# A change to a kernel

A Trainium2 kernel in raw Bass. Each change is traced through the code before it is run; then its result is given, and at the end why.

## The inputs

From the reference program:

~~~python
D_MODEL = 1024
BATCH = 1
SEQ = 512
DEPTH = 1
DEC_BATCH = 8
DEC_SEQ = 4
PAST_LEN = 4096
PAGE_SIZE = 128
RWKV_HEADS = 8
RWKV_HEAD_DIM = 64
RWKV_WIDTH = RWKV_HEADS * RWKV_HEAD_DIM
LORA_W = 64
LORA_A = 64
LORA_V = 32
LORA_G = 128
RWKV_SPLITS = (RWKV_WIDTH, 2 * RWKV_WIDTH, 3 * RWKV_WIDTH, 3 * RWKV_WIDTH + LORA_W, 3 * RWKV_WIDTH + LORA_W + LORA_A)
RWKV_COLS = 3 * RWKV_WIDTH + LORA_W + LORA_A + LORA_G
GN_EPS = RWKV_HEAD_DIM * 1e-5
CONV_WIDTH = 31
CONV_CH = 512
CONV_BUF = CONV_WIDTH - 1
N_MEM = 256
MEM_HEADS = 4
MEM_HEAD_DIM = 128
MEM_WIDTH = MEM_HEADS * MEM_HEAD_DIM
N_BRANCH = 3
OFF_GLU = RWKV_COLS
OFF_Q = OFF_GLU + 2 * CONV_CH
OFF_GATE = OFF_Q + MEM_WIDTH
IN_COLS = OFF_GATE + N_BRANCH * D_MODEL
N_EXPERTS = 128
TOP_K = 8
D_EXPERT = 256
D_SHARED = 256
ROUTED_SCALE = 2.5
MOE_BLOCK = 64
LN_EPS = 1e-5
ALPHA = (2 * DEPTH) ** 0.25
BETA = (8 * DEPTH) ** -0.25
kernel_name = 'rwkv7_conformer_memattn_moe_deepnorm_step'
~~~

The reference program's inputs, by name, type and shape:

~~~text
x_prompt: float32 [1, 512, 1024]
x_sample: float32 [8, 4, 1024]
state_wkv: float32 [1, 8, 8, 64, 64]
state_shift: float32 [1, 8, 1024]
state_conv: float32 [1, 8, 30, 512]
cache_mem_k: float32 [1, 8, 256, 4, 128]
cache_mem_v: float32 [1, 8, 256, 4, 128]
mem_prompt: float32 [1, 256, 1024]
w_in: float32 [1, 1024, 6400]
w_in_vmix: float32 [0, 1024, 32]
mu_shift: float32 [1, 1792]
mu_vmix: float32 [0, 32]
w0: float32 [1, 512]
w_up: float32 [1, 64, 512]
a0: float32 [1, 512]
a_up: float32 [1, 64, 512]
v0: float32 [0, 512]
v_up: float32 [0, 32, 512]
g_up: float32 [1, 128, 512]
k_k: float32 [1, 512]
k_a: float32 [1, 512]
r_k: float32 [1, 8, 64]
lnx_g: float32 [1, 512]
lnx_b: float32 [1, 512]
w_o_a: float32 [1, 512, 1024]
conv_w: float32 [1, 31, 512]
conv_b: float32 [1, 512]
cn_g: float32 [1, 512]
cn_b: float32 [1, 512]
w_o_b: float32 [1, 512, 1024]
w_mem_kv: float32 [1, 1024, 1024]
w_o_c: float32 [1, 512, 1024]
w_out: float32 [1, 1024, 1024]
ln1_g: float32 [1, 1024]
ln1_b: float32 [1, 1024]
ln2_g: float32 [1, 1024]
ln2_b: float32 [1, 1024]
w_router: float32 [1, 1024, 128]
b_router: float32 [1, 128]
w_e1: float32 [1, 128, 1024, 256]
w_e3: float32 [1, 128, 1024, 256]
w_e2: float32 [1, 128, 256, 1024]
w_s1: float32 [1, 1024, 256]
w_s3: float32 [1, 1024, 256]
w_s2: float32 [1, 256, 1024]
~~~

## The kernel

This version passes the check below. Parts that the changes do not touch are left out, as marked.

~~~python
from contextlib import ExitStack
import concourse.bass as bass
from concourse import mybir
F32 = mybir.dt.float32
BF16 = mybir.dt.bfloat16
U32 = mybir.dt.uint32
I32 = mybir.dt.int32
ALU = mybir.AluOpType
ACT = mybir.ActivationFunctionType
AX = mybir.AxisListType
ds = bass.ds
P = 128
# ... lines 13 to 19 left out
W = 512
# ... lines 21 to 33 left out
NE, TOPK, DE = 128, 8, 256
# ... lines 35 to 39 left out
SLOTS = 64
FAR = 8192.0
TILES = [(i * P, P) for i in range(SEQ // P)] + [(SEQ, NS)]
NTT = len(TILES)
# ... lines 44 to 94 left out
        self.arena = self.sb("arena", [P, ARENA])
# ... lines 96 to 113 left out
    def sem(self, name):
        name = REUSED.get(name, name)
        if name not in self.sems:
            self.sems[name] = self.nc.alloc_semaphore(name=name)
        return self.sems[name]
# ... lines 119 to 133 left out
def load_programs(m, io):
# ... lines 135 to 138 left out
    sem = m.sem
    def sync(sp):
        sp.dma_start(m.at(O_WBUF, 2, KD, P)[:, 0], io["w_in"][OFF_GLU // P]).then_inc(sem("w_in_loaded_0"), 16)
        for g in range(X_PARTS):
            ks = slice(g * KD // X_PARTS, (g + 1) * KD // X_PARTS)
# ... lines 144 to 149 left out
    def gpsimd(pool):
# ... lines 151 to 154 left out
        spread = m.at(O_SPREAD, P)
        pool.memset(spread, 0.0)
# ... lines 157 to 188 left out
        for j in range(KW):
            for h in range(2):
                cols = spread[:, h * HD:(h + 1) * HD]
# ... lines 192 to 198 left out
        for _ in range(4):
            pool.sem_inc(sem("constants_ready"), 1)
# ... lines 201 to 241 left out
O_LORA = O_BKEY
# ... lines 243 to 246 left out
O_SPREAD = O_SMALL + 32
# ... lines 248 to 264 left out
def piece(q, first, every, count):
    i, rest = divmod(q - first, every)
    return i if rest == 0 and 0 <= i < count else None
def front_programs(m, io):
# ... lines 269 to 287 left out
    up, down, before = m.at(O_UP, KW, SEQ), m.at(O_DOWN, KW, SEQ), cum
    squares, norm, restart = m.at(O_SQUARES, KW, NT), m.at(O_NORM, NT), m.at(O_RESTART, SEQ)
    w_wa, w_g, spread = m.at(O_LORA, W), m.at(O_LORA + W, W), m.at(O_SPREAD, P)
# ... lines 291 to 296 left out
    sem = m.sem
# ... lines 298 to 367 left out
    def gpsimd(pool):
# ... lines 369 to 375 left out
        for h in range(2):
            r = slice(h * HD, (h + 1) * HD)
# ... lines 378 to 383 left out
    def tensor(pe):
# ... lines 385 to 500 left out
        def prepare(q):
            for g, (at, bank) in enumerate(LORA_AT):
                if at == q:
                    j, r = g // 2, slice(64 * (g % 2), 64 * (g % 2) + 64)
# ... lines 505 to 545 left out
            for j, (at, bank) in enumerate(SPREAD_AT):
                if at == q:
# ... lines 548 to 554 left out
                    for h, (a, b) in enumerate(halves):
                        mm = pe.matmul(m.ps[bank + h][:, 0:HALF], spread[32 * j:32 * j + 32, :],
# ... lines 557 to 588 left out
    def scalar(act):
        act.sem_inc(s_free, 2)
        def copy_tiles(first, tile, count, func):
            with act.Fori(0, count // 2) as i:
                for u in range(2):
                    act.wait_ge(s_mm, 2 * i + first + u + 1)
# ... lines 595 to 597 left out
                    act.wait_ge(s_ev, 2 * i + first + u + 1)
                    act.sem_inc(s_free, 1)
# ... lines 600 to 610 left out
        def copy_half(q):
# ... lines 612 to 617 left out
            act.activation(proj[:, t, 1 + a:1 + b], m.ps[h][:, 0:HALF], ACT.Copy, scale=one_mu[:, t - T_RW:t - T_RW + 1])\
               .then_inc(s_hev, 1)
        def attend(q):
            b = piece(q, 1, 3, BS)
            if b is not None:
                act.wait_ge(sem("sample_maxima"), b + 1)
                act.activation(sprob[:, b % 2, :], sample_half(b), ACT.Exp, bias=sstat[:, 0, b:b + 1], scale=SCALE,
# ... lines 625 to 631 left out
            if b is not None:
                act.wait_ge(sem("sample_att"), b + 1)
                act.wait_ge(sem("sprob_ready"), b + 1)
                act.activation(srows[:, b, :], sample_half(b)[:, 0:P], ACT.Copy, scale=sstat[:, 3, b:b + 1])\
                   .then_inc(sem("sample_att_copied"), 1)
            h = piece(q, 3, 6, MH)
            if h is not None:
                act.wait_ge(sem("maxima"), h + 1)
                for i in range(4):
                    last = act.activation(probs[:, i, :], m.ps[4 + i // 2][:, (i % 2) * NM:(i % 2 + 1) * NM], ACT.Exp,
                                          bias=stats[:, i:i + 1], scale=SCALE, accum_out=stats[:, 8 + i:9 + i])
# ... lines 643 to 652 left out
        def prepare(q):
# ... lines 654 to 680 left out
            if q == N_STEP - 3:
# ... lines 682 to 684 left out
                act.activation(up, cum[:, :, 0:SEQ], ACT.Exp, scale=RATE)
                act.activation(down, cum[:, :, 0:SEQ], ACT.Exp, scale=-RATE)
            if q == N_STEP - 1:
                act.wait_ge(s_lerp, N_STEP - 2)
                act.activation(decay_s, rate[:, :, SEQ:NT], ACT.Exp, scale=-RATE).then_inc(sem("sample_decay"), 1)
            if q == N_STEP - 2:
                act.wait_ge(sem("rates_before"), 1)
                act.drain()
                act.activation(before[:, :, 0:SEQ], rate[:, :, 0:SEQ], ACT.Exp, scale=-RATE).then_inc(sem("decays_ready"), 1)
# ... lines 694 to 708 left out
    def vector(dve):
# ... lines 710 to 793 left out
        def prepare(q):
# ... lines 795 to 823 left out
            if q == SCAN_AT + KW:
                dve.tensor_tensor(rate[:, :, 0:SEQ], cum[:, :, 0:SEQ], rate[:, :, 0:SEQ], ALU.subtract)\
# ... lines 826 to 870 left out
def wkv_programs(m, io):
# ... lines 872 to 875 left out
    up, down, before = m.at(O_UP, KW, SEQ), m.at(O_DOWN, KW, SEQ), m.at(O_BEFORE, KW, NT)
# ... lines 877 to 894 left out
    heads = [slice(h * HD, (h + 1) * HD) for h in range(2)]
    sem = m.sem
# ... lines 897 to 926 left out
    def gpsimd(pool):
# ... lines 928 to 936 left out
        def sample_step(t):
# ... lines 938 to 940 left out
            for g in range(4 - VECTOR_ROWS):
                rows = slice(8 * g, 8 * g + 8)
# ... lines 943 to 952 left out
                pool.tensor_tensor(s, s, stmp[:], ALU.subtract)
# ... lines 954 to 968 left out
        pool.sem_inc(sem("sample_values_placed"), 1)
        for t in range(TS):
            sample_step(t)
            pool.drain()
            pool.sem_inc(sem("sample_steps_done"), 1)
# ... lines 974 to 1096 left out
    def scalar(act):
        def values(n):
            act.activation(vvec[n % 2], val[:, :, n * CH:(n + 1) * CH], ACT.Copy).then_inc(s_v, 1)
        def level(n, lv):
            blocks = slice(0, 3, 2 if lv == LEVELS - 2 else 1)
# ... lines 1102 to 1106 left out
        act.sem_inc(s_yc, 1)
        values(0)
        values(1)
        for n in range(-1, NCH):
            more = n + 1 < NCH
            if n >= 0:
                act.wait_ge(s_u, n + 1)
                act.activation(rhs, b_rhs, ACT.Copy, scale=-1.0).then_inc(s_un, 1)
# ... lines 1115 to 1131 left out
    def vector(dve):
        def vectors(n):
            cols, u = slice(n * CH, (n + 1) * CH), n % 2
# ... lines 1135 to 1146 left out
        def first_inverse(n):
            for g in range(G):
                dve.tensor_tensor(grown[1][:, 2 * g:2 * g + 2, 0, :], one, xs[n % 2][:, 2 * g:2 * g + 2, 1, :], ALU.subtract)                   .then_inc(s_ma, 1)
# ... lines 1150 to 1161 left out
        dve.sem_inc(s_sd, 1)
# ... lines 1163 to 1206 left out
def merge_programs(m, io):
# ... lines 1208 to 1220 left out
    sem = m.sem
# ... lines 1222 to 1224 left out
    I = KD // 2
    halves = [slice(h * HALF, (h + 1) * HALF) for h in range(2)]
    prompt = [slice(h * SEQ // 2, (h + 1) * SEQ // 2) for h in range(2)]
# ... lines 1228 to 1233 left out
    def sync(sp):
# ... lines 1235 to 1259 left out
        sp.dma_start(m.at(O_WR, KD, NE), io["w_router"][0].rearrange("(k p) n -> p k n", p=P)).then_inc(sem("router_loaded"), 16)
        sp.dma_start(m.at(O_BR, NE), io["b_router"][0:1, :].to_broadcast([P, NE])).then_inc(sem("router_bias_loaded"), 16)
# ... lines 1262 to 1342 left out
    def scalar(act):
# ... lines 1344 to 1350 left out
        def sums(i, u):
# ... lines 1352 to 1356 left out
            for h in range(2):
                j = 2 * u + h
                if i == 0:
                    last = act.activation(cdev[:, halves[h]], sum_bank(u, h)[:, 0:HALF], ACT.Copy, scale=-1.0 / W)
                elif i == 1:
                    last = act.activation(means[:, j, 0:SEQ], sum_bank(u, h)[:, :], ACT.Copy, scale=-1.0 / HD)
                elif i == 2:
                    last = act.activation(cdev[:, halves[h]], sum_bank(u, h)[:, 0:HALF], ACT.Sqrt, scale=1.0 / W, bias=m.eps[:, 1:2])
                else:
                    last = act.activation(ysq[:, j, 0:SEQ], sum_bank(u, h)[:, :], ACT.Sqrt, scale=1.0 / HD, bias=m.eps[:, 0:1])
# ... lines 1367 to 1373 left out
        for j in range(KW):
            last = act.activation(conv[:, j, :], conv[:, j, :], ACT.Silu, scale=m.vec[:, V_CG + j:V_CG + j + 1],
                                  bias=m.vec[:, V_CBB + j:V_CBB + j + 1])
        last.then_inc(sem("conv_ready"), 1)
        for i in range(I):
            for u in range(2):
                if (i, u) == (3, 0):
                    act.wait_ge(sem("sample_sums"), 1)
                    act.activation(sdev, sample_bank(u), ACT.Copy, scale=-1.0 / HD).then_inc(sem("sample_means"), 1)
                if (i, u) == (3, 1):
                    act.wait_ge(sem("sample_sums"), 2)
                    act.activation(sdev, sample_bank(u), ACT.Sqrt, scale=1.0 / HD, bias=m.eps[:, 0:1])\
# ... lines 1386 to 1390 left out
    def vector(dve):
        def step(x, i, u):
# ... lines 1393 to 1401 left out
            dve.sem_inc(s_free, 1)
# ... lines 1403 to 1420 left out
        def sample_step(t):
# ... lines 1422 to 1425 left out
            for g in range(4 - VECTOR_ROWS, 4):
                rows = slice(8 * g, 8 * g + 8)
# ... lines 1428 to 1435 left out
                dve.tensor_tensor(s, s, vtmp[:], ALU.subtract)
# ... lines 1437 to 1445 left out
        dve.sem_inc(s_free, 2)
# ... lines 1447 to 1472 left out
        for i in range(I):
            for u in range(2):
# ... lines 1475 to 1485 left out
                if (i, u) == (3, 1):
# ... lines 1487 to 1491 left out
                    for j in range(KW):
                        finish(j, slice(SEQ, NT))
# ... lines 1494 to 1499 left out
                else:
                    finish(i, slice(0, SEQ))
        dve.sem_inc(sem("rwkv_ready"), 1)
# ... lines 1503 to 1513 left out
O_BR = O_WR + D
O_MSTAT = O_BR + NE
O_SCORE = O_MSTAT + 64
O_WEXP = (O_TOP, O_TOP + WEXP, 0, WEXP)
AHEAD = 2
NEP = NE + 2 * AHEAD
O_PLACE = O_SCORE + NTT * NE
O_HT = O_MERGED + KD * NT
O_INFO = O_HT + KD * NT
O_LN = O_INFO + NTT * NEP * 3
assert O_PLACE + NTT * NEP <= O_MERGED and O_LN + 2 * D <= O_TOP
# ... lines 1525 to 1528 left out
O_REST = O_PLACE + NTT * NEP
O_PICK = O_REST + NTT * NE
assert O_PICK + 3 * NE <= O_MERGED
O_SMALLS = O_LN + 2 * D
assert O_SMALLS + 8 * NTT + 32 <= O_TOP
O_OH = O_TOP + 2 * WEXP
# ... lines 1535 to 1540 left out
O_XTE = O_XG + 2 * D
# ... lines 1542 to 1557 left out
SUMMED = 2
# ... lines 1559 to 1561 left out
BASE_DONE = 17 + 2 * (NTT - SUMMED)
# ... lines 1563 to 1568 left out
NP = NE // 2
EARLY_GROUPS = ((0, 0, 3), (0, 1, 2))
O_TOKEN = O_REST + NTT * 8
O_SPREADH = O_TOKEN + SUMMED * P
assert O_SPREADH + SUMMED * P <= O_MERGED
# ... lines 1574 to 1578 left out
def mix_programs(m, io):
    merged, hT = m.at(O_MERGED, KD, NT), m.at(O_HT, KD, NT)
    wout, xr, z = m.at(O_WOUT, KD, D), m.at(O_XROWS, 2, D), m.at(O_LNZ, 2, D)
    lnp, junk, wr = m.at(O_LN, 2, D), m.at(O_JUNK, D), m.at(O_WR, KD, NE)
# ... lines 1583 to 1585 left out
    stats, score = m.at(O_MSTAT, NTT, 8), m.at(O_SCORE, NTT, NE)
    place, info, bias = m.at(O_PLACE, NTT, NEP), m.at(O_INFO, NTT * NEP * 3), m.at(O_BR, NE)
    info = info.bitcast(BF16).rearrange("p (a e x) -> p a e x", a=NTT, e=NEP)
    picked, counts, rest = m.at(O_OH, NTT, NE), m.at(O_OH + NTT * NE, NTT, NE), m.at(O_REST, NTT, NE)
    sel, rank, gated = (m.at(O_PICK + x * NE, NE) for x in range(3))
    top8, small = m.at(O_SMALLS, NTT, 8), m.at(O_SMALLS + 8 * NTT, 32)
    xg, yg = m.at(O_XG, 2, D), m.at(O_YG, 2, D)
    xt, onehot = m.at(O_XTE, 2, KD, P), m.at(O_OH, 2 * NTT * SLOTS).bitcast(BF16)
    onehot = onehot.rearrange("p (v a e s) -> p v a e s", v=2, a=NTT, e=2)
    hid, sil, hidT, found = m.at(O_HE, DE), m.at(O_SE, DE), m.at(O_HTE, 2, P), m.at(O_GATES, 4, 3)
    token, spread = m.at(O_TOKEN, SUMMED * P), m.at(O_SPREADH, SUMMED * P).bitcast(BF16)
    spread = spread.rearrange("p (v t n) -> p v t n", v=2, t=SUMMED)
    parts, left, lnp2 = m.at(O_PARTS, 3 * D // 2).bitcast(BF16), m.at(O_LEFT, 512), m.at(O_LN2, 2, D)
    parts = parts.rearrange("p (x d) -> p x d", x=3)
    s_part = [m.sem(f"output_parts_{h}") for h in range(2)]
# ... lines 1601 to 1603 left out
    sem = m.sem
# ... lines 1605 to 1609 left out
    s_oh, s_slot, s_idx = sem("one_hot_ready"), sem("slots_found"), sem("slot_indices_ready")
    s_in = [sem(f"rows_gathered_{v}") for v in range(2)]
    s_out = [sem(f"rows_scattered_{v}") for v in range(2)]
    s_t, s_xt = sem("pair_rows_turned"), sem("pair_rows_copied")
    s_gu, s_sil, s_hid = sem("pair_products"), sem("pair_silu"), sem("pair_hidden")
    s_ht, s_hc, s_y = sem("hidden_turned"), sem("hidden_copied"), sem("pair_output")
    s_yv, s_ya, s_y1 = sem("output_scaled_vector"), sem("output_scaled_scalar"), sem("pair_output_right")
    s_w1 = [[sem(f"expert_{name}_{v}") for name in ("gate", "up")] for v in range(2)]
    s_gate = sem("pair_gate_products")
    s_w2 = [sem(f"expert_w2_{v}") for v in range(2)]
    s_rounds, s_read = sem("rounds_known"), sem("slot_pieces_read")
    pieces = m.at(O_PIECES, 6)
    res, w2s, spart = m.at(O_RES, NTT, D), m.at(O_W2S, 2, D), m.at(O_SPART, PART)
    alpha = m.at(O_ALPHA, P)
    fold32, fold64 = m.at(O_FOLD32, BS * TS), m.at(O_FOLD64, HD)
    fstats, fjunk = m.at(O_CSTAT, NTT, 8), m.at(O_CJUNK, D)
    s_bp, s_base = sem("base_product"), sem("base_copied")
    s_low = [sem(f"low_ranks_loaded_{i}") for i in range(NTT - 1)]
    s_mid = [sem(f"middle_ranks_loaded_{i}") for i in range(NTT - 1)]
    s_high = [sem(f"high_ranks_loaded_{i}") for i in range(NTT - 1)]
    s_all, s_fsum, s_fmean, s_fsq = (
        sem("ranks_added"), sem("final_sums"), sem("final_mean"), sem("final_squares"))
    s_fvar, s_fdev, s_y_out = sem("final_variance"), sem("final_deviation"), sem("final_rows")
    S = SLOTS
    p_slot, p_turn, p_gu, p_y = m.ps[0], m.ps[1], m.ps[2], m.ps[3]
    p_ht = p_slot[:, 8:8 + 2 * P]
    def z_bank(i, h):
        n = TILES[i][1]
        at = HD * h if n <= HD else 0
        return m.ps[2 * (i % 2) + h][at:at + n, :]
    def final_bank(i, h):
        return m.ps[(4, 6, 0, 2, 4)[i] + h]
    def rounds(eng):
        eng.wait_ge(s_rounds, 1)
        return eng.value_load(m.rounds[0:1, 0:1], min_val=1, max_val=MAX_ROUNDS)
    def sync(sp):
        sp.wait_ge(sem("x_again_1"), 16)
        for e in (2, 3):
            prefetch_expert(sp, m, io, e)
        for i, (c0, n) in enumerate(TILES):
            if i == NTT - 1:
                sp.wait_ge(s_z, NTT)
                for e in (0, 1):
                    prefetch_expert(sp, m, io, e)
            sp.wait_ge(s_h, i + 1)
            if i < NTT - 1:
# ... lines 1656 to 1661 stand in the diff
            sp.wait_ge(s_gate, NP * r + done + 1)
            for t in range(2):
                load_w1(sp, m, io, e + t, 2 * v + t, 0, s_w1[v][0])
            sp.wait_ge(s_gu, NP * r + done + 1)
            for t in range(2):
                load_w1(sp, m, io, e + t, 2 * v + t, 1, s_w1[v][1])
            sp.wait_ge(s_y1, NP * r + done + 1)
            for t in range(2):
                load_w2(sp, m, io, e + t, 2 * v + t, s_w2[v])
        with sp.Fori(0, count) as r:
            with sp.Fori(0, NP // 2 - 1) as i:
                for v in range(2):
                    load(r, 2 * i + v, v, 4 * i + 4 + 2 * v)
            with sp.If(r < count - 1):
                for v in range(2):
                    load(r, NP - 2 + v, v, 2 * v)
        routed = io["routed_rows"].rearrange("(t k) d -> t k d", k=TOPK)
        def ranks(i, place, first, n, s):
            for a in range(2):
                t0 = TILES[i][0] + a * HD
                sp.dma_start(m.arena[:, place[i][a]:place[i][a] + n // 2 * D],
                             routed[t0:t0 + HD, first:first + n, :].rearrange("t (x k) d -> t x (k d)", x=2)).then_inc(s[i], 16)
        sp.wait_ge(s_base, BASE_DONE)
        for x, name in enumerate(("ln2_g", "ln2_b")):
            sp.dma_start(lnp2[:, x, :], io[name][0:1, :].to_broadcast([P, D])).then_inc(sem("ln2_loaded"), 16)
        sp.wait_ge(s_out[1], (16 * NP // 2) * count)
        ranks(2, O_LOW, 0, 4, s_low)
        sp.wait_ge(s_xt, 2 * NP * count)
        ranks(3, O_LOW, 0, 4, s_low)
        sp.wait_ge(s_out[0], (16 * NP // 2) * count + 16)
        for i in (2, 3):
            ranks(i, O_MID, 4, 2, s_mid)
        sp.wait_ge(s_out[1], (16 * NP // 2) * count + 16)
        for i in (2, 3):
            ranks(i, O_HIGH, 6, 2, s_high)
        sp.dma_start(spart, io["routed_rows"][SEQ * TOPK:NT * TOPK].rearrange("(b y k) d -> y b (k d)", b=BS, k=2)[4:4 * SB])\
          .then_inc(sem("sample_ranks_loaded"), 16)
        for g, i in enumerate(LAST):
            c0, n = TILES[i]
            sp.wait_ge(s_y_out, g + 1)
            if i < NTT - 1:
                sp.dma_start(io["out_y_p"][0, c0:c0 + n, :], res[:, i, :]).then_inc(sem("outputs_written"), 16)
            else:
                sp.dma_start(io["out_y_s"].rearrange("b t d -> (b t) d"), res[0:BS * TS, i, :])\
                  .then_inc(sem("outputs_written"), 16)
        sp.wait_ge(sem("outputs_written"), 16 * OUT_ALL)
    def gpsimd(pool):
        pool.memset(score[:, NTT - 1, :], 1.0).then_inc(sem("score_zeroed"), 1)
        for x, name in enumerate(("ln1_g", "ln1_b")):
            pool.dma_start(lnp[:, x, :], io[name][0:1, :].to_broadcast([P, D]))\
                .then_inc(sem("ln1_loaded"), 16)
        pool.wait_ge(sem("tile_merged"), KD)
        for i, (c0, n) in enumerate(TILES):
            if i >= 2:
                pool.wait_ge(s_mean, i - 1)
            pool.dma_start(xr[0:n, i % 2, :], io["x_rows"][c0:c0 + n, :]).then_inc(sem(f"x_again_{i}"), 16)
        pool.wait_ge(s_mean, NTT)
# ... lines 1719 to 1736 stand in the diff
        pool.wait_ge(sem("h_rows_out_1"), 32)
        def gather(g, v, w):
            pool.wait_ge(s_idx, g + 2)
            pool.wait_ge(s_t, 2 * g + 2)
            pool.sem_inc(sem("gathers_begun"), 1)
            pool.indirect_dma_start(xg[:, v, :], None, io["h_rows"][:, :],
                                    bass.IndirectOffsetOnAxis(ap=m.index[:, w, 0:1], axis=0),
                                    bounds_check=NT - 1, oob_is_err=False).then_inc(s_in[v], 16)
        pool.sem_inc(s_t, 4)
        for n in range(AHEAD):
            gather(n, n, n)
        count = rounds(pool)
        with pool.Fori(0, count) as r:
            with pool.Fori(0, NP // 4) as i:
                for u in range(4):
                    n = 4 * i + u
                    gather(NP * r + n + AHEAD, u % 2, (u + AHEAD) % 4)
                    pool.wait_ge(s_yv, NP * r + n + 2)
                    pool.wait_ge(s_ya, NP * r + n + 2)
                    pool.sem_inc(sem("scatters_begun"), 1)
                    pool.indirect_dma_start(io["routed_rows"][:, :],
                                            bass.IndirectOffsetOnAxis(ap=m.index[:, u, 1:2], axis=0),
                                            yg[:, u % 2, :], None,
                                            bounds_check=NT * TOPK - 1, oob_is_err=False).then_inc(s_out[u % 2], 16)
    def tensor(pe):
        def product(i, ks):
            c0, n = TILES[i]
            if i >= 2 and ks[0] == 0:
                pe.wait_ge(s_mean, i - 1)
            for k in ks:
                if i == 0:
                    pe.wait_ge(sem("tile_merged"), k + 1)
                for h in range(2):
                    mm = pe.matmul(z_bank(i, h), merged[:, k, c0:c0 + n], wout[:, k, h * 512:(h + 1) * 512],
                                   start=(k == 0), stop=(k == KD - 1))
            if ks[-1] == KD - 1:
                mm.then_inc(s_z, 1)
        def turn_h(i):
            c0, n = TILES[i]
            pe.wait_ge(s_h, i + 1)
            if i >= 1:
                pe.wait_ge(s_hc0, i)
            for k in range(KD):
                mm = pe.transpose(m.ps[4 + k // 4][:, (k % 4) * n:(k % 4 + 1) * n], z[0:n, i % 2, k * P:(k + 1) * P],
                                  m.ident[0:n, 0:n])
            mm.then_inc(s_ht0, 1)
        def route(i):
            c0, n = TILES[i]
            pe.wait_ge(s_hc0, i + 1)
            if i >= 2:
                pe.wait_ge(s_rc, i - 1)
            for k in range(KD):
                mm = pe.matmul(m.ps[6 + i % 2][0:n, 0:NE], hT[:, k, c0:c0 + n], wr[:, k, :], start=(k == 0), stop=(k == KD - 1))
            mm.then_inc(s_rt, 1)
        def shared_half(x, j, first, base, bank):
            for k in range(KD):
                mm = pe.matmul(m.ps[bank][:, x * THIRD:(x + 1) * THIRD], ws[x][:, k, j * P:(j + 1) * P],
                               m.arena[:, ds(first + (base + k * NT), THIRD)], start=(k == 0), stop=(k == KD - 1))
            return mm
        def shared(x, g):
            j, third, bank = EARLY_GROUPS[g]
            mm = shared_half(x, j, third * THIRD, O_HT, bank)
            if x == 1:
                mm.then_inc(s_sh, 1)
        def shared_late(i):
            j, x = (0, 2) if i == 0 else (1, i - 1)
            pe.wait_ge(s_sa, 2 + i)
            pe.wait_ge(s_xt, 2 * 8 * (i + 1) + 2)
            shared_half(0, j, x * THIRD, O_HT, 1)
            shared_half(1, j, x * THIRD, O_HT, 1).then_inc(s_sh, 1)
        def shared_rows(t, h):
            for j in range(2):
                pe.matmul(final_bank(t, h)[:, :], sact[:, j, t * P:(t + 1) * P], w2s[:, j, h * 512:(h + 1) * 512],
                          start=False, stop=False)
            for k in range(4):
                mm = pe.matmul(final_bank(t, h)[:, k * P:(k + 1) * P], hT[:, 4 * h + k, t * P:(t + 1) * P], alpha,
                               start=False, stop=False)
            mm.then_inc(s_bp, 1)
        def base(t, h):
            n, cols = RES_ROWS[t], slice(t * P, (t + 1) * P)
            pe.wait_ge(s_base, 17 + 2 * (t - SUMMED))
            done = 36 + 4 * t
            if h == 0:
                pe.wait_ge(s_xt, 2 * done + 2)
            else:
                pe.wait_ge(s_yv, done + 1)
                pe.wait_ge(s_ya, done + 1)
            bank = m.ps[(1, 3)[h]]
            for j in range(2):
                pe.matmul(bank[0:n, :], sact[:, j, cols] if n == P else ssam[:, j, :], w2s[:, j, h * 512:(h + 1) * 512],
                          start=(j == 0), stop=False)
            for k in range(4):
# ... lines 1829 to 1838 stand in the diff
            for h in range(2):
                for k in range(n):
                    for a in range(2):
                        part = m.at(place[i][a], n * D)
                        mm = pe.matmul(final_bank(i, h)[a * HD:(a + 1) * HD, :], fold64,
                                       part[:, k * D + h * 512:k * D + (h + 1) * 512],
                                       start=False, stop=(place is O_HIGH))
            return mm
        def summed(i):
            n = RES_ROWS[i]
            for h in range(2):
                pe.matmul(final_bank(i, h)[0:n, :], m.ident[0:n, 0:n], res[0:n, i, h * 512:(h + 1) * 512], start=True, stop=False)
        def find_slots(g, n, v):
            pe.wait_ge(s_oh, g + 1)
            pe.wait_ge(s_read, g + 1)
            for i in range(NTT):
                mm = pe.matmul(p_slot[:, 0:12], onehot[:, v, i].rearrange("p e s -> p (e s)"),
                               info[:, i, ds(2 * n, 2), :].rearrange("p e x -> p (e x)"), start=(i == 0), stop=(i == NTT - 1))
            mm.then_inc(s_slot, 1)
        def turn(v, x):
            for c in range(4 * x, 4 * x + 4):
                mm = pe.transpose(p_turn[:, (c % 4) * P:(c % 4 + 1) * P], xg[:, v, c::KD], m.ident[:, :])
            mm.then_inc(s_t, 1)
        first, second = range(KD // 2), range(KD // 2, KD)
        pe.wait_ge(sem("w_out_loaded"), 32)
        product(0, range(KD))
        product(1, range(KD))
        turn_h(0)
        pe.wait_ge(sem("router_loaded"), 16)
        for i in range(2, NTT):
            product(i, first)
            route(i - 2)
            product(i, second)
            turn_h(i - 1)
        route(NTT - 2)
        pe.wait_ge(sem("shared_loaded"), 32)
        pe.wait_ge(s_mean, NTT - 1)
        shared(0, 0)
        turn_h(NTT - 1)
        route(NTT - 1)
        pe.wait_ge(s_hc0, NTT)
        pe.wait_ge(s_pick, 4)
        pe.matmul(m.ps[4][:, :], m.upper[:, 0, :], picked[:, 0:4, :].rearrange("p a n -> p (a n)"), start=True, stop=False)
        pe.matmul(m.ps[4][:, :], m.ones[:, :], counts[:, 0:4, :].rearrange("p a n -> p (a n)"), start=False, stop=True)\
          .then_inc(s_pos, 1)
        pe.wait_ge(s_pick, NTT)
        pe.matmul(m.ps[5][:, 0:NE], m.upper[:, 0, :], picked[:, 4, :], start=True, stop=False)
        pe.matmul(m.ps[5][:, 0:NE], m.ones[:, :], counts[:, 4, :], start=False, stop=True)
        pe.matmul(m.ps[5][:, NE:2 * NE], m.ones[:, :], counts[:, 4, :], start=True, stop=False)
# ... lines 1888 to 1904 stand in the diff
        pe.wait_ge(s_xt, 1)
        turn(0, 1)
        pe.wait_ge(s_sa, 2)
        pe.sem_inc(s_bp, 16)
        def pairs(r, first, end, acts=2, bases=0):
            with pe.Fori(first, end) as i:
                for v in range(2):
                    pair(r, i, v, acts, bases)
        def pair(r, i, v, acts, bases):
            n = 2 * i + v
            pe.wait_ge(s_xt, 2 * NP * r + 2 * n + 2)
            for x in range(2):
                pe.wait_ge(s_w1[v][x], (32 * NP // 2) * r + 32 * i + 32)
                for c in range(KD):
                    for t in range(2):
                        mm = pe.matmul(p_gu[t * S:(t + 1) * S, x * DE:(x + 1) * DE], xt[:, v, c, t * S:(t + 1) * S],
                                       w13[2 * v + t][:, x, c, :], start=(c == 0), stop=(c == KD - 1))
                mm.then_inc((s_gate, s_gu)[x], 1)
            pe.wait_ge(s_sa, acts)
            if bases:
                pe.wait_ge(s_base, bases)
            pe.wait_ge(s_in[1 - v], (16 * NP // 2) * r + 16 * i + 16 * v + 16)
            turn(1 - v, 0)
            pe.wait_ge(s_hc, NP * r + n + 1)
            find_slots(NP * r + n + AHEAD, n + AHEAD, v)
            pe.wait_ge(s_part[0], NP * r + n + 1)
            spread_rows(1 - v, 0, 0)
            pe.wait_ge(s_xt, 2 * NP * r + 2 * n + 3)
            turn(1 - v, 1)
            pe.wait_ge(s_hid, NP * r + n + 1)
            pe.wait_ge(s_read, NP * r + n + AHEAD + 2)
            for j in range(2):
                mm = pe.transpose(p_ht[:, j * P:(j + 1) * P], hid[:, j::2], m.ident[:, :])
            mm.then_inc(s_ht, 1)
            spread_rows(1 - v, 1, 0)
            pe.wait_ge(s_yv, NP * r + n + 1)
            pe.wait_ge(s_ya, NP * r + n + 1)
            pe.wait_ge(s_w2[v], (32 * NP // 2) * r + 32 * i + 32)
            pe.wait_ge(s_hc, NP * r + n + 2)
            for h in range(2):
                if h == 1:
                    pe.wait_ge(s_part[1], NP * r + n + 1)
                    for t in range(SUMMED):
                        spread_rows(1 - v, t, 1)
                    pe.wait_ge(s_yv, NP * r + n + 2)
                for j in range(2):
                    for t in range(2):
# ... lines 1952 to 1954 left out
        with pe.Fori(0, count) as r:
# ... lines 1956 to 1961 left out
                pe.wait_ge(sem("shared_down_loaded"), 16)
                pe.wait_ge(s_base, 17)
            for t in range(SUMMED):
# ... lines 1965 to 1967 left out
                if t < SUMMED - 1:
                    pairs(r, 18 + 2 * t, 20 + 2 * t, 6)
            for t in range(SUMMED, NTT):
                pairs(r, 16 + 2 * t, 18 + 2 * t, 6, 17 + 2 * (t - SUMMED))
# ... lines 1972 to 1975 left out
        pe.wait_ge(s_yv, NP * count + 1)
        pe.wait_ge(s_ya, NP * count + 1)
        for h in range(2):
            pe.wait_ge(s_part[h], NP * count + 1)
            for t in range(SUMMED):
                mm = spread_rows(1, t, h, last=True)
        mm.then_inc(s_all, SUMMED)
# ... lines 1983 to 1997 left out
        for h in range(2):
            for k in range(2):
                mm = pe.matmul(final_bank(NTT - 1, h)[0:BS * TS, :], fold32,
                               spart[:, k * D + h * 512:k * D + (h + 1) * 512], start=False, stop=(k == 1))
        mm.then_inc(s_all, 1)
    def scalar(act):
# ... lines 2004 to 2019 left out
        def scores(i):
            n = TILES[i][1]
            act.wait_ge(s_rt, i + 1)
            act.activation(score[0:n, i, :], m.ps[6 + i % 2][0:n, 0:NE], ACT.Sigmoid).then_inc(s_rc, 1)
# ... lines 2024 to 2045 left out
        act.sem_inc(s_ya, 1)
# ... lines 2047 to 2049 left out
        def pairs(r, first, end):
            with act.Fori(first, end) as i:
                for u in range(4):
                    n = 4 * i + u
                    act.wait_ge(s_gu, NP * r + n + 1)
                    act.activation(sil, p_gu[:, 0:DE], ACT.Silu).then_inc(s_sil, 1)
                    copy_turned(NP * r + n + 1, 1 - u % 2)
                    act.wait_ge(s_y1, NP * r + n + 1)
                    act.wait_ge(s_out[u % 2], (16 * NP // 2) * r + 32 * i + 16 * (u // 2) + 16)
                    act.activation(yg[:, u % 2, 512:D], p_y[:, :], ACT.Copy, scale=found[:, u, 2:3]).then_inc(s_ya, 1)
        with act.Fori(0, count) as r:
            for g in range(4):
                pairs(r, 2 * g, 2 * g + 2)
                with act.If(r < 1):
                    act.wait_ge(s_sh, 3 + g)
                    act.activation(ssil[:, 0, :], m.ps[1][:, 0:THIRD], ACT.Silu).then_inc(s_ss, 1)
            pairs(r, 8, NP // 4)
        act.activation(fstats[:, 0, 7:8], m.eps[:, 1:2], ACT.Sqrt)
        for g, i in enumerate(LAST):
            n, st, zi = RES_ROWS[i], fstats[0:RES_ROWS[i], i, :], res[0:RES_ROWS[i], i, :]
            act.wait_ge(s_all, g + 1)
            for h in range(2):
                last = act.activation(zi[:, h * 512:(h + 1) * 512], final_bank(i, h)[0:n, :], ACT.Copy, accum_out=st[:, h:h + 1])
            last.then_inc(s_fsum, 1)
            act.wait_ge(s_fmean, g + 1)
            act.activation(fjunk[0:n, :], zi, ACT.Square, bias=st[:, 3:4], accum_out=st[:, 4:5]).then_inc(s_fsq, 1)
            act.wait_ge(s_fvar, g + 1)
            act.activation(st[:, 6:7], st[:, 5:6], ACT.Sqrt).then_inc(s_fdev, 1)
    def vector(dve):
        slot5 = m.slot[:, 0:S].rearrange("p (a e s) -> p a e s", a=1, e=1).to_broadcast([P, NTT, 2, S])
        def one_hot(n, v):
            at = place[:, :, ds(2 * n, 2)].rearrange("p a (e o) -> p a e o", o=1).to_broadcast([P, NTT, 2, S])
            dve.tensor_tensor(onehot[:, v], slot5, at, ALU.is_equal).then_inc(s_oh, 1)
        def slots_out(g, w):
            dve.wait_ge(s_slot, g + 1)
            for t in range(2):
                rows = slice(t * S, (t + 1) * S)
                last = dve.tensor_copy(pieces[rows, :], p_slot[rows, 6 * t:6 * t + 6])
            last.then_inc(s_read, 1)
            dve.drain()
            dve.scalar_tensor_tensor(out=found[:, w, 0:1], in0=pieces[:, 0:1], scalar=FAR, in1=pieces[:, 1:2],
                                     op0=ALU.add, op1=ALU.add)
            dve.tensor_reduce(found[:, w, 2:3], pieces[:, 2:5], AX.X, ALU.add)
            dve.drain()
            dve.tensor_copy(m.index[:, w, 0:1], found[:, w, 0:1])
            dve.scalar_tensor_tensor(out=m.index[:, w, 1:2], in0=found[:, w, 0:1], scalar=float(TOPK), in1=pieces[:, 5:6],
                                     op0=ALU.mult, op1=ALU.add).then_inc(s_idx, 1)
        def shared_product(g, j, cols, bank):
            dve.wait_ge(s_ss, g + 1)
# ... lines 2099 to 2104 stand in the diff
            x, zi, st = xr[0:n, i % 2, :], z[0:n, i % 2, :], stats[0:n, i, :]
            dve.wait_ge(s_z, i + 1)
            dve.wait_ge(sem(f"x_again_{i}"), 16)
            if i >= 2:
                dve.wait_ge(sem(f"h_rows_out_{i % 2}"), 16 * (i // 2))
                dve.wait_ge(s_ht0, i - 1)
            for h in range(2):
                cols = slice(h * 512, (h + 1) * 512)
                dve.scalar_tensor_tensor(out=zi[:, cols], in0=x[:, cols], scalar=ALPHA, in1=z_bank(i, h),
                                         op0=ALU.mult, op1=ALU.add, accum_out=st[:, h:h + 1])
            dve.drain()
            dve.tensor_tensor(st[:, 2:3], st[:, 0:1], st[:, 1:2], ALU.add)
            dve.drain()
            dve.tensor_scalar(st[:, 3:4], st[:, 2:3], -1.0 / D, None, ALU.mult).then_inc(s_mean, 1)
        def norm(i):
            n = TILES[i][1]
            zi, st = z[0:n, i % 2, :], stats[0:n, i, :]
            dve.wait_ge(s_sq, i + 1)
            dve.tensor_scalar(st[:, 5:6], st[:, 4:5], 1.0 / D, LN_EPS, ALU.mult, ALU.add).then_inc(s_var, 1)
            dve.scalar_tensor_tensor(out=zi, in0=zi, scalar=st[:, 3:4], in1=lnp[0:n, 0, :], op0=ALU.add, op1=ALU.mult)
            dve.wait_ge(s_dev, i + 1)
            dve.reciprocal(st[:, 7:8], st[:, 6:7])
            dve.drain()
            dve.scalar_tensor_tensor(out=zi, in0=zi, scalar=st[:, 7:8], in1=lnp[0:n, 1, :], op0=ALU.mult, op1=ALU.add)\
               .then_inc(s_h, 1)
        def pick(i):
            dve.wait_ge(s_rc, i + 1)
            dve.tensor_tensor(sel, score[:, i, :], bias, ALU.add)
            dve.drain()
            dve.max(top8[:, i, :], sel)
            dve.drain()
            dve.match_replace(rest[:, i, :], top8[:, i, :], sel, -1e30)
            dve.drain()
            if i < NTT - 1:
                dve.tensor_tensor(picked[:, i, :], rest[:, i, :], sel, ALU.not_equal)
                dve.drain()
                dve.tensor_tensor(counts[:, i + 1, :], counts[:, i, :], picked[:, i, :], ALU.add).then_inc(s_pick, 1)
            else:
                dve.tensor_tensor(picked[:, i, :], rest[:, i, :], sel, ALU.not_equal)
                dve.drain()
                dve.tensor_scalar(picked[:, i, :], picked[:, i, :], m.valid[:, 0:1], None, ALU.mult).then_inc(s_pick, 1)
            dve.drain()
        def weigh(i):
            dve.scalar_tensor_tensor(out=gated, in0=picked[:, i, :], scalar=1.0, in1=score[:, i, :],
                                     op0=ALU.mult, op1=ALU.mult, accum_out=den[:, i:i + 1])
            if i >= SUMMED:
                dve.tensor_tensor_scan(rank, m.ones[:, :], picked[:, i, :], 0.0, ALU.mult, ALU.add)
            dve.tensor_scalar(rest[:, i, :], picked[:, i, :], -ABSENT, ABSENT, ALU.mult, ALU.add)
            dve.drain()
            dve.tensor_scalar(den[:, i:i + 1], den[:, i:i + 1], 1e-30, 1.0 / ROUTED, ALU.max, ALU.mult)
            if i >= SUMMED:
                dve.tensor_scalar(info[:, i, 0:NE, 5], rank, -1.0, None, ALU.add)
# ... lines 2157 to 2163 stand in the diff
            dve.tensor_scalar(info[:, i, 0:NE, 1], m.ones[:, :], m.row[:, 0:1], None, ALU.mult)
        for i in range(SUMMED):
            dve.memset(info[:, i, 0:NE, 5], TOPK * FAR)
        dve.wait_ge(sem("score_zeroed"), 1)
        dve.wait_ge(sem("ln1_loaded"), 32)
        dve.wait_ge(sem("router_bias_loaded"), 16)
        for i in range(NTT):
            if i >= 2:
                pick(i - 2)
            mean(i)
            if i >= 2:
                weigh(i - 2)
            norm(i)
        dve.sem_inc(s_hc, 1)
        dve.sem_inc(s_idx, 1)
        dve.sem_inc(s_read, 1)
        pick(NTT - 2)
        weigh(NTT - 2)
        pick(NTT - 1)
        weigh(NTT - 1)
        dve.wait_ge(s_pos, 1)
        dve.tensor_tensor(place[:, 0:4, 0:NE], m.ps[4][:, :].rearrange("p (a n) -> p a n", a=4), rest[:, 0:4, :], ALU.add)
        dve.wait_ge(s_pos, 2)
# ... lines 2187 to 2192 stand in the diff
        dve.tensor_reduce(most, m.ps[5][:, NE:2 * NE], AX.X, ALU.max)
        dve.tensor_scalar(place[:, :, NE:NEP], place[:, :, 0:NEP - NE], -float(S), None, ALU.add)
        dve.drain()
        dve.tensor_scalar(top8[:, 0, 0:MAX_ROUNDS - 1], m.slot[:, 1:MAX_ROUNDS], float(SLOTS), most, ALU.mult, ALU.is_lt)
        dve.drain()
        dve.tensor_reduce(more, top8[:, 0, 0:MAX_ROUNDS - 1], AX.X, ALU.add)
        dve.drain()
        dve.tensor_scalar(m.rounds[:, :], more, 1.0, None, ALU.add).then_inc(s_rounds, 1)
        slots_out(1, 1)
# ... lines 2202 to 2210 stand in the diff
            dve.drain()
            for j in range(2):
                dve.tensor_copy(ssam[:, j, :].rearrange("p (b t) -> p b t", b=BS), sample_cols(sact[:, j, SEQ:NT]))
            for k in range(KD):
                dve.tensor_copy(hsam[:, k, :].rearrange("p (b t) -> p b t", b=BS), sample_cols(hT[:, k, SEQ:NT]))
            last = dve.tensor_reduce(fold64, m.ident[:, :].rearrange("p (n x) -> p n x", x=2), AX.X, ALU.add)
            last.then_inc(s_base, 17)
        dve.tensor_scalar(alpha, m.ident[:, :], ALPHA, None, ALU.mult)
        dve.tensor_reduce(fold32.rearrange("p (b t) -> p b t", b=BS),
                          m.ident[:, :].rearrange("p (t x b) -> p b t x", t=TS, x=4), AX.X, ALU.add)
        def split(v, h):
            cols = slice(h * 512, (h + 1) * 512)
            dve.tensor_copy(parts[:, 0, cols], yg[:, v, cols])
            dve.drain()
            dve.tensor_tensor(left, yg[:, v, cols], parts[:, 0, cols], ALU.subtract)
            dve.drain()
            dve.tensor_copy(parts[:, 1, cols], left)
            dve.drain()
            dve.tensor_tensor(parts[:, 2, cols], left, parts[:, 1, cols], ALU.subtract).then_inc(s_part[h], 1)
        count = rounds(dve)
        def pair(r, i, u):
            n = 4 * i + u
            one_hot(n + AHEAD, u % 2)
            dve.wait_ge(s_sil, NP * r + n + 1)
            dve.tensor_tensor(hid, p_gu[:, DE:2 * DE], sil, ALU.mult).then_inc(s_hid, 1)
            dve.wait_ge(s_out[u % 2], (16 * NP // 2) * r + 32 * i + 16 * (u // 2) + 16)
            slots_out(NP * r + n + AHEAD, (u + AHEAD) % 4)
            dve.tensor_scalar(spread[:, u % 2].rearrange("p t n -> p (t n)"), token, found[:, u, 0:1], None, ALU.is_equal)
            dve.wait_ge(s_ht, NP * r + n + 1)
            dve.tensor_copy(hidT.rearrange("p j s -> p (j s)"), p_ht).then_inc(s_hc, 1)
            dve.wait_ge(s_y, NP * r + n + 1)
            dve.tensor_scalar(yg[:, u % 2, 0:512], p_y[:, :], found[:, u, 2:3], None, ALU.mult)\
               .then_inc(s_yv, 1)
            dve.drain()
            split(u % 2, 0)
            dve.wait_ge(s_ya, NP * r + n + 2)
            split(u % 2, 1)
        def pairs(r, first, end):
            with dve.Fori(first, end) as i:
                for u in range(4):
                    pair(r, i, u)
        with dve.Fori(0, count) as r:
            for g in range(4):
                j, x = divmod(2 + g, 3)
                pairs(r, 2 * g, 2 * g + 2)
                with dve.If(r < 1):
# ... lines 2257 to 2261 left out
            pairs(r, 8, 8 + SUMMED)
            with dve.Fori(8 + SUMMED, 8 + NTT) as i:
# ... lines 2264 to 2300 left out
def program(nc, m, io):
# ... lines 2302 to 2308 left out
    with nc.Block() as block:
        @block.sync
        def _(sp):
# ... lines 2312 to 2316 left out
            sp.sem_inc(s_seen, 1)
            mix_sync(sp)
        @block.gpsimd
        def _(pool):
# ... lines 2321 to 2327 left out
            pool.sem_inc(s_cleared, 1)
# ... lines 2329 to 2332 left out
        def _(pe):
# ... lines 2334 to 2338 left out
            pe.sem_inc(s_seen, 1)
            mix_tensor(pe)
        @block.scalar
        def _(act):
# ... lines 2343 to 2351 left out
            act.sem_inc(s_seen, 1)
            mix_scalar(act)
        @block.vector
        def _(dve):
# ... lines 2356 to 2362 left out
            dve.sem_inc(s_seen, 1)
            mix_vector(dve)
SHAPES = {
# ... lines 2366 to 2370 left out
    "w_router": (1, D, NE), "b_router": (1, NE), "w_e1": (1, NE, D, DE), "w_e3": (1, NE, D, DE),
    "w_e2": (1, NE, DE, D), "w_s1": (1, D, DE), "w_s3": (1, D, DE), "w_s2": (1, DE, D),
# ... lines 2373 to 2420 left out
~~~

## The check

Each version is built for the chip and then run in the instruction-level simulator with its race detector on. The run must end, and the outputs must be finite and agree with the reference within bounds. A version can fail by a data race, a semaphore race, a deadlock, NaN or inf, wrong values, a read of memory that it has not written, or a refusal by the build. The simulator fills memory that was never written with NaN and refuses most reads of bytes that still belong to an earlier tile.

## Change 1, to the kernel above

~~~diff
--- before.py
+++ after.py
@@ -1656,6 +1656,7 @@
                 sp.dma_start(io["h_rows"][c0:c0 + n, :], z[0:n, i % 2, :]).then_inc(sem(f"h_rows_out_{i % 2}"), 16)
         for v in range(2):
             sp.wait_ge(s_in[v], 16)
+        sp.wait_ge(sem("weights_cut"), 1)
         sp.dma_start(w2s, io["w_s2"][0].rearrange("(k p) n -> p k n", p=P)).then_inc(sem("shared_down_loaded"), 16)
         count = rounds(sp)
         def load(r, done, v, e):
@@ -1719,18 +1720,6 @@
         pool.wait_ge(sem("h_rows_out_0"), 32)
         for v in range(2):
             pool.dma_start(xg[:, v, :], io["x_rows"][0:P, :]).then_inc(s_out[v], 16)
-        for i in range(NTT):
-            pool.wait_ge(sem("weights_scaled"), i + 1)
-            pool.tensor_copy(info[:, i, 0:NE, 2], score[:, i, :])
-            pool.drain()
-            pool.tensor_tensor(score[:, i, :], score[:, i, :], info[:, i, 0:NE, 2], ALU.subtract)
-            pool.drain()
-            pool.tensor_copy(info[:, i, 0:NE, 3], score[:, i, :])
-            pool.drain()
-            pool.tensor_tensor(info[:, i, 0:NE, 4], score[:, i, :], info[:, i, 0:NE, 3], ALU.subtract)\
-                .then_inc(sem("weight_pieces"), 1)
-        pool.drain()
-        pool.tensor_copy(info[:, :, NE:NEP, :], info[:, :, 0:NEP - NE, :]).then_inc(sem("weight_pieces"), 1)
         for v in range(2):
             pool.wait_ge(s_out[v], 16)
         pool.wait_ge(sem("h_rows_out_0"), 48)
@@ -1829,10 +1818,10 @@
                 mm = pe.matmul(bank[0:n, k * P:(k + 1) * P], hT[:, 4 * h + k, cols] if n == P else hsam[:, 4 * h + k, :], alpha,
                                start=False, stop=(k == 3))
             mm.then_inc(s_bp, 1)
-        def spread_rows(v, t, h, first=False, last=False):
+        def spread_rows(v, t, h, last=False):
             for x in range(3):
                 mm = pe.matmul(final_bank(t, h)[:, :], spread[:, v, t, :], parts[:, x, h * 512:(h + 1) * 512],
-                               start=first and x == 0, stop=last and x == 2)
+                               start=False, stop=last and x == 2)
             return mm
         def fold(i, place, n, s):
             pe.wait_ge(s[i], 32)
@@ -1888,17 +1877,17 @@
         pe.matmul(m.ps[5][:, NE:2 * NE], m.ones[:, :], picked[:, 4, :], start=False, stop=True).then_inc(s_pos, 1)
         shared(1, 0)
         pe.wait_ge(s_mean, NTT)
-        pe.wait_ge(sem("weight_pieces"), NTT)
+        pe.wait_ge(sem("first_weights"), 1)
         find_slots(0, 0, 0)
         shared(0, 1)
-        pe.wait_ge(sem("weight_pieces"), NTT + 1)
         find_slots(1, 1, 1)
         shared(1, 1)
         pe.wait_ge(s_rc, NTT)
-        for h in range(2):
-            pe.wait_ge(s_part[h], 1)
-            for t in range(SUMMED):
-                spread_rows(1, t, h, first=True)
+        pe.wait_ge(s_yv, 1)
+        for t in range(SUMMED):
+            for h in range(2):
+                pe.matmul(final_bank(t, h)[:, :], spread[:, 1, t, :], onehot[:, 1, 0:NTT - 1].rearrange("p a e s -> p (a e s)"),
+                          start=True, stop=False)
         count = rounds(pe)
         pe.wait_ge(s_in[0], 16)
         turn(0, 0)
@@ -2099,6 +2088,14 @@
             dve.tensor_tensor(sact[:, j, cols], m.ps[bank][:, THIRD:2 * THIRD], ssil[:, g, :], ALU.mult).then_inc(s_sa, 1)
         def third(x):
             return slice(x * THIRD, (x + 1) * THIRD)
+        def cut(experts, rest):
+            dve.tensor_copy(info[:, :, experts, 2], score[:, :, experts])
+            dve.drain()
+            dve.tensor_tensor(rest, score[:, :, experts], info[:, :, experts, 2], ALU.subtract)
+            dve.drain()
+            dve.tensor_copy(info[:, :, experts, 3], rest)
+            dve.drain()
+            return dve.tensor_tensor(info[:, :, experts, 4], rest, info[:, :, experts, 3], ALU.subtract)
         den, scale = small[:, 0:NTT], small[:, 8:8 + NTT]
         def mean(i):
             n = TILES[i][1]
@@ -2157,7 +2154,7 @@
             dve.drain()
             dve.reciprocal(scale[:, i:i + 1], den[:, i:i + 1])
             dve.drain()
-            dve.tensor_scalar(score[:, i, :], gated, scale[:, i:i + 1], None, ALU.mult).then_inc(sem("weights_scaled"), 1)
+            dve.tensor_scalar(score[:, i, :], gated, scale[:, i:i + 1], None, ALU.mult)
         dve.memset(counts[:, 0, :], 0.0)
         for i in range(NTT):
             dve.memset(info[:, i, 0:NE, 0], i * P - FAR)
@@ -2187,6 +2184,7 @@
         dve.tensor_tensor(place[:, 4, 0:NE], m.ps[5][:, 0:NE], rest[:, 4, :], ALU.add)
         dve.drain()
         one_hot(0, 0)
+        cut(slice(0, 2 * AHEAD), sel[:, 0:2 * AHEAD * NTT].rearrange("p (a n) -> p a n", a=NTT)).then_inc(sem("first_weights"), 1)
         one_hot(1, 1)
         slots_out(0, 0)
         most, more = small[:, 24:25], small[:, 25:26]
@@ -2202,9 +2200,11 @@
         shared_product(0, 0, third(0), 3)
         for x in range(2 * SUMMED):
             dve.tensor_scalar(token[:, x * S:(x + 1) * S], m.slot[:, 0:S], float(x * S), None, ALU.add)
-        dve.sem_inc(s_yv, 1)
+        dve.memset(spread[:, 1], 0.0).then_inc(s_yv, 1)
         shared_product(1, 0, third(1), 2)
-        dve.memset(spread[:, 1], 0.0)
+        cut(slice(2 * AHEAD, NE), score[:, :, 2 * AHEAD:NE]).then_inc(sem("weights_cut"), 1)
+        dve.drain()
+        dve.tensor_copy(info[:, :, NE:NEP, :], info[:, :, 0:NEP - NE, :])
         for h in range(2):
             dve.memset(parts[:, :, h * 512:(h + 1) * 512], 0.0).then_inc(s_part[h], 1)
         def shared_samples():
~~~

### Trace

1. The hunks, in order:
- `sync`: new wait `weights_cut` ≥ 1 before the DMA into `w2s`.
- `gpsimd`: the splitting of `score` into `info[..., 2:5]` and the copy of `info` columns NE:NEP are removed, with the `weights_scaled` waits and the `weight_pieces` increments.
- `spread_rows`: the `first` argument goes, `start=False` always.
- `tensor`: `find_slots(0,...)` waits on `first_weights`. The banks 4 to 7 are opened by zero matmuls of `spread[:, 1, t]` against `onehot[:, 1, 0:4]`, after `s_yv` ≥ 1 instead of `s_part`.
- `vector`: new `cut(experts, rest)`. `weigh` loses its increment. `cut(0:4)` goes to `sel` scratch between the two one-hots. The memset of `spread[:, 1]` moves up and carries the `s_yv` increment. `cut(4:NE)` works in place in `score`, then drain and padding copy.

2. Shapes of the first cut. `AHEAD` = 2 and `NTT` = 5, so `sel[:, 0:20]` becomes [P, 5, 4], inside the 128 columns of `sel`. `score[:, :, 0:4]` and `info[:, :, 0:4, 2]` are [P, 5, 4] too. All operands are SBUF, fp32 or bf16, with at most three dims, legal on VectorE. The parameter `rest` shadows the outer tile only inside `cut`. The arithmetic is the old one: high piece, residual, middle piece, low piece.

3. Does the cut read `score` before `weigh(NTT-1)` has landed? The same engine wrote it, and the Trainium skill's VectorE page warns that its pipeline flush does not make a read-after-write safe. Between them stand the `place` adds and an explicit `dve.drain()` before `one_hot(0, 0)`. That drain also covers `sel`, last read in `pick(NTT-1)`, and the `info` fields 0, 1 and 5. Inside `cut` each dependent pair has its own drain.

4. PE side for pairs 0 and 1. `find_slots(0,0,0)` reads experts 0 and 1, `find_slots(1,1,1)` experts 2 and 3. Both are in 0:4, and `first_weights` is on the last op of that cut. The earlier fields are behind drains. The second call waits `s_oh` ≥ 2 and `s_read` ≥ 2; the latter comes from `dve.sem_inc(s_read, 1)` plus `slots_out(0, 0)`, which needs only `s_slot` ≥ 1. No cycle.

5. Is the rest of `info` ready for the loop? At r=0, n=0, `find_slots(2, 2, 0)` reads experts 4 and 5. The PE has no wait on `weights_cut`. It waits `s_oh` ≥ 3, and the third increment comes from `one_hot(n + AHEAD, ...)` in `pair`, which VectorE issues after the second cut and its `dve.drain()`. The cut has therefore landed. For a middle trip, n=30 reads experts 64 and 65, older still.

6. The padding copy has no drain right behind it. It writes experts 128 to 131, read first at n=62 (`n + AHEAD` = 64). Each earlier pair has `dve.drain()` calls in `slots_out` and `split` before the increments that PE meets, so it is closed. Its source, experts 0:4 with all six fields, is complete: fields 2 to 4 were cut before several drains. In a second round experts 0 to 3 come through those padding columns as before.

7. Concurrent accesses during the second cut. PE's `find_slots(1, ...)` reads experts 2 and 3; the cut writes 4 to 127, disjoint bytes. In any case VectorE passed `slots_out(1, 1)`, which waits on that matmul. The in-place subtract has identical `in0` and output patterns, so no partial overlap. Experts 0:4 of `score` stay unreduced, and no printed later line reads them.

8. `w2s`. Its address is left out; an overlap with `score` would explain the new wait. Formerly the gathers followed GpSimd's splitting and its `pool.drain()`, so `s_in` covered it. Now `sp.wait_ge(sem("weights_cut"), 1)` is on the last op that reads `score`, with earlier ops drained. Can this block? The second cut follows `shared_product(1, ...)`, fed by ACT's `s_ss` from `shared(1, 1)`. `prefetch_expert` and the h-row stores precede the SP wait, and PE reaches `shared(1, 1)` without anything SP issues later. No deadlock.

9. Removed GpSimd waits. `weights_scaled` ordered only the splitting. The gather still waits `s_idx`, the h-row semaphores and `s_out`. Could something written after the old `weight_pieces` wait now land in `score` early? Expert reloads for v=0 go to `O_TOP` and above, while `score` and `place` end below `O_MERGED` and `info` below `O_LN`, which is below `O_TOP`. Those for v=1 go to 0 and `WEXP`, already prefetched before scoring. The addresses of `ssil`, `sact` and `sil` are left out and cannot be checked.

10. The zero matmuls. The moving operand `onehot[:, 1, 0:4]` is 4·2·64 = 512 bf16 values, exactly one bank of output. Is it written? PE waited `s_oh` ≥ 2 in `find_slots(1, ...)`. Its values are 0 or 1, so zero weights give finite zeros, without needing `parts`. `spread[:, 1]` is set by the memset that carries `s_yv`. It lies at `O_REST`+296 to +552 with `token` at +40 to +296; `rest`'s last reads there precede the drain.

11. PSUM reuse. Each bank 4 to 7 gets one `start=True` over 512 columns and 128 partitions, setting every written bit. VectorE's last reads of banks 4 and 5 are the `place` adds and the `most` reduction. These precede the `s_yv` memset with drains between. ACT's reads of 6 and 7 are behind `pe.wait_ge(s_rc, NTT)`. Later accumulations keep `start=False`.

12. The dropped `s_part` wait. The first `spread_rows(1, 0, 0)` in `pair` follows `pe.wait_ge(s_part[0], 1)`, and the right half follows `s_part[1]` ≥ 1. The zeroed `parts` is thus awaited. `onehot[:, 1]` is next written at u=1, after VectorE waited `s_y` ≥ 1, which PE raises after the zero matmuls; matmuls complete in order. `s_yv` still gains exactly one at start, from the same engine, so every later threshold holds.

13. Weighing. No printed line yields a fault. The riskiest new access is the loop's read of `info` for experts 4 and up without a wait on `weights_cut`; `find_slots`' wait on `s_oh` ≥ 3 behind the cut's drain closes it. The remaining risk is in the left-out addresses. The forecast is a pass.

Verdict before the run: it passes the check (chance of passing: 86 in 100).

### Result

The version passed the check. It also gave the right result on a Trainium2 chip.

## Why change 1 passed

A near version failed with a data race:

~~~text
RaceCondition: Single-core race (core 0)
WRITE(arena) without proper synchronization with prior op READ(arena) which is DVE instruction #711, but this WRITE is only synchronized with DVE instructions through #700. The current op is SDMA packets on HWDGE queue of SP (qSPDynamicHW) engines 0,1,2,3,4,5,6,7,8,9,10,11,12,13,14,15 (#155 on engine 0).
Prior Instruction I-11244 : DVE TensorTensor out=[dt.bfloat16@arena_set+68528:[[103952, 128], [792, 5], [6, 124]]] in=[dt.float32@arena_set+23086:[[51976, 128], [128, 5], [1, 124]], dt.bfloat16@arena_set+68527:[[103952, 128], [792, 5], [6, 124]]] op=AluOpType.subtract 
[cut]
~~~

From that version to this one:

~~~diff
--- before.py
+++ after.py
@@ -1657,4 +1657,5 @@
         for v in range(2):
             sp.wait_ge(s_in[v], 16)
+        sp.wait_ge(sem("weights_cut"), 1)
         sp.dma_start(w2s, io["w_s2"][0].rearrange("(k p) n -> p k n", p=P)).then_inc(sem("shared_down_loaded"), 16)
         count = rounds(sp)
@@ -2202,5 +2203,5 @@
         dve.memset(spread[:, 1], 0.0).then_inc(s_yv, 1)
         shared_product(1, 0, third(1), 2)
-        cut(slice(2 * AHEAD, NE), score[:, :, 2 * AHEAD:NE])
+        cut(slice(2 * AHEAD, NE), score[:, :, 2 * AHEAD:NE]).then_inc(sem("weights_cut"), 1)
         dve.drain()
         dve.tensor_copy(info[:, :, NE:NEP, :], info[:, :, 0:NEP - NE, :])
~~~

The riskiest point is the reuse of `score`'s bytes. `sync` first waits for `s_in[v]` ≥ 16, then loads `w2s`. In the kernel before the change, GpSimd issued `gather` after its splitting of `score`, which ended in `pool.drain()` and the padding copy, so those waits also covered the splitting.

The change moves the splitting to VectorE. From VectorE the gathers now wait directly only on `s_idx`, raised by `slots_out(0, 0)` and `slots_out(1, 1)`, and both calls precede the second `cut`. So `s_in` no longer covers it.

The near version's message shows this. DVE #711 subtracts [5, 124] fp32 values, experts 4 to 127 of `score`, into `info[..., 4]`. An SP-queue DMA writes `arena` while ordered only through DVE #700. The write line is not named. It is likely the `w2s` load, since the repair puts its wait directly before it.

Here the last subtract of `cut` carries `.then_inc(sem("weights_cut"), 1)`, and `sp.wait_ge(sem("weights_cut"), 1)` stands before that load. Earlier reads in `cut` are closed by its `dve.drain()` calls. The rule comes from the message and the code: a DMA overwriting reused bytes must wait for the last read on the engine that now performs it. The Trainium skill's overview agrees that engines synchronise only through semaphores.

The trace in hindsight. The forecast was right. Step 8 decided it: it named the lost cover of `s_in`, the possible overlap of `w2s` with `score`, and the wait that closes it. The address of `w2s` is left out, so that overlap was a guess; the near version's race makes it likely. Step 10 is false in one place: "It lies at `O_REST`+296 to +552" gives the whole of `spread`; `spread[:, 1]` is +424 to +552. Its conclusion stands. Step 9 left `ssil`, `sact` and `sil` open; the passing run, with the race detector on, reports no fault there.

To carry over. When work moves from one engine to another, list each DMA that reuses its operands' bytes and check whether its wait covered that work only through the old engine's drains or waits. If so, it needs a wait that covers the new engine's last read.
